# A change to a kernel

A Trainium2 kernel in Tile for eight cores. Each change is traced through the code before it is run; then its result is given, and at the end why.

## The inputs

From the reference program:

~~~python
D_MODEL = 1024
BATCH = 1
SEQ = 512
DEPTH = 1
N_META = 16
D_FF = 2816
RET_HEADS = 4
RET_DK = 256
RET_DV = 512
RET_CHUNK = 128
ATT_HEADS = 8
ATT_DH = 128
IDX_HEADS = 8
IDX_DH = 64
TOPK_MAX = 256
DSA_QBLOCK = 32
ROPE_THETA = 10000.0
EPS = 1e-6
RET_QK = RET_HEADS * RET_DK
RET_V = RET_HEADS * RET_DV
ATT_W = ATT_HEADS * ATT_DH
IDX_Q = IDX_HEADS * IDX_DH
IN_SPLITS = (RET_QK, RET_QK, RET_V, RET_V, ATT_W, ATT_W, ATT_W, IDX_Q, IDX_DH, IDX_HEADS, D_MODEL, D_MODEL)
D_IN = sum(IN_SPLITS)
kernel_name = 'hybrid_retention_dsa_macaron'
_drawn_inputs = setup_float32
def setup_float32(seed: int = 0) -> dict:
    key = jax.random.key(0)
    ks = jax.random.split(key, 16)
    f32 = jnp.float32
    def dense(k, fan_in, fan_out):
        return jax.random.normal(k, (DEPTH, fan_in, fan_out), f32) * fan_in ** -0.5
    def gain(k, shape):
        return 1.0 + 0.02 * jax.random.normal(k, shape, f32)
    return {
        'x': jax.random.normal(ks[0], (BATCH, SEQ, D_MODEL), f32),
        'meta_tokens': jax.random.normal(ks[1], (N_META, D_MODEL), f32),
        'ffn1_norm': gain(ks[2], (DEPTH, D_MODEL)),
        'ffn1_w_gate': dense(ks[3], D_MODEL, D_FF),
        'ffn1_w_up': dense(ks[4], D_MODEL, D_FF),
        'ffn1_w_down': dense(ks[5], D_FF, D_MODEL),
        'mix_norm': gain(ks[6], (DEPTH, D_MODEL)),
        'w_in': dense(ks[7], D_MODEL, D_IN),
        'w_ret_out': dense(ks[8], RET_V, D_MODEL),
        'w_att_out': dense(ks[9], ATT_W, D_MODEL),
        'w_mix_out': dense(ks[10], D_MODEL, D_MODEL),
        'ffn2_norm': gain(ks[11], (DEPTH, D_MODEL)),
        'ffn2_w_gate': dense(ks[12], D_MODEL, D_FF),
        'ffn2_w_up': dense(ks[13], D_MODEL, D_FF),
        'ffn2_w_down': dense(ks[14], D_FF, D_MODEL),
        'final_norm': gain(ks[15], (D_MODEL,)),
    }
def setup_float32(seed=0):
    import zlib
    import numpy as np
    out = dict(_drawn_inputs(seed))
    spreads = {}
    factors = {'ffn1_norm': 5.001, 'mix_norm': 3.563, 'ffn2_norm': 7.467, 'final_norm': 2.86}
    for name, (base, spread) in spreads.items():
        noise = np.random.default_rng([zlib.crc32(name.encode()), seed]).standard_normal(out[name].shape)
        drawn = base * np.exp(spread * noise) if base else spread * noise
        out[name] = __import__('jax').numpy.asarray(drawn.astype(out[name].dtype))
    for name, factor in factors.items():
        out[name] = (out[name] * factor).astype(out[name].dtype)
    return out
def setup_inputs():
    return {k: jnp.asarray(v).astype(jnp.bfloat16) for k, v in setup_float32(0).items()}
~~~

## The kernel

This version passes the check below. Parts that the changes do not touch are left out, as marked.

~~~python
import ml_dtypes
import numpy as np
import concourse.bass as bass
from concourse import mybir
from concourse.kernels.custom_comms import mesh
from concourse.kernels.custom_comms.operand import DstId, remote_transfer
from concourse.libnrt import PhysicalAddress, get_dma_mask_from_physical, logical_to_physical_core_id
BF = mybir.dt.bfloat16
HF = mybir.dt.float16
F32 = mybir.dt.float32
ALU = mybir.AluOpType
ACTF = mybir.ActivationFunctionType
AX = mybir.AxisListType
N_META = 16
SEQ = 512
T = SEQ + N_META
EPS = 1e-6
NEG = -1e30
HALVES = ((0, 256), (256, 272))
NT = (32, 34)
O_RQ, O_RK, O_RV, O_RG = 0, 1024, 2048, 4096
O_AQ, O_AK, O_AV = 6144, 7168, 8192
O_IQ, O_IK, O_IW, O_GR, O_GA = 9216, 9728, 9792, 9800, 10824
def input_shard_spec():
    c = ("core_a", "core_b", "hbm")
    return {
        "ffn1_w_gate": (None, None, c),
        "ffn1_w_up": (None, None, c),
        "ffn1_w_down": (None, c, None),
        "ffn2_w_gate": (None, None, c),
        "ffn2_w_up": (None, None, c),
        "ffn2_w_down": (None, c, None),
        "w_ret_out": (None, c, None),
    }
def _tables():
# ... lines 36 to 39 left out
    def rope(d, reps, pp):
        f = (10000.0 ** (-np.arange(0, d, 2, dtype=np.float64) / d)).astype(np.float32)
        ang = (f[:, None] * pp.astype(np.float32)[None, :]).astype(np.float64)
        return np.stack([np.tile(np.cos(ang), (reps, 1)), np.tile(np.sin(ang), (reps, 1))], 1)
# ... lines 44 to 65 left out
    pR, pa = np.arange(128) // 16, np.arange(128) % 16
# ... lines 67 to 70 left out
    for r in range(8):
        for i in range(4):
            f = np.exp(lg[pR // 2] * (own_tok[r][16 * i + pa] + 16 - 264.0))
            tdec[r, :, i] = f
            tdec[r, :, 4 + i] = f * f / 512.0
    t["pair"] = ((pa[:, None] == pa[None, :]) & (pR[:, None] // 2 == pR[None, :] // 2)).astype(np.float32)
    t["sel"] = (pa[:, None] == np.arange(16)[None, :]).astype(ml_dtypes.bfloat16)
    t["kdec"] = kdec
    t["tdec"] = tdec
    eye = np.eye(128)
    t["eyes"] = np.stack([eye, (p % 64)[:, None] == (p % 64)[None, :]], 1).astype(np.float16)
    t["trib"] = np.stack([p[None, :] >= p[:, None], eye], 1).astype(ml_dtypes.bfloat16)
    return t
def kernel(tc, ins, outs):
    nc = tc.nc
    groups = [list(range(8))]
    tabs = {k: nc.inline_tensor(np.ascontiguousarray(v), name="tab_" + k) for k, v in _tables().items()}
    pid = nc.sync.partition_id()
    pidv = nc.vector.partition_id()
    pidt = nc.tensor.partition_id()
    def xchg(out, in_, stream, rearrange=None, repeat=None, sizes=None):
        mesh.tile_mesh_einops_device(
            tc, out, in_, rearrange=rearrange, repeat=repeat, sizes=sizes, replica_groups=groups, stream=stream
        )
# ... lines 95 to 115 left out
    ):
        def acc(shape, dt=F32, name="acc"):
            return PS.tile(shape, dt, name=name, tag="acc")
        def aux(shape, dt=F32, name="aux"):
            return PX.tile(shape, dt, name=name, tag="aux")
        def tf(shape, name):
            return TM.tile(shape, F32, name=name, tag="f", bufs=7)
        def th(shape, name, dt=HF):
            return TM.tile(shape, dt, name=name, tag="h", bufs=8)
        gate = [None]
        def raw(i):
            return getattr(i, "ins", i)
        def after(inst):
            gate[0] = raw(inst)
        def order(inst, first, reason):
            tc.add_manual_dep(
                raw(inst),
                first.name,
                mybir.DependencyInfo(mybir.DependencyClass.Sync, mybir.DependencyReason.DATA),
                reason=reason,
            )
        def load(out, in_, eng=None):
            d = (eng or nc.sync).dma_start(out=out, in_=in_)
            if gate[0] is not None:
                order(d, gate[0], "pace the loads")
                gate[0] = None
            return d
        mm = nc.tensor.matmul
        TT = nc.vector.tensor_tensor
        act_fn = nc.scalar.activation
        def table(name):
            nc.scalar.preload_act_table_set(name)
        LNEXP, SILU, ARS = "natural_log_exp_and_others", "silu_and_others", "abs_reciprocal_sqrt_and_small"
        bigA = S.tile([128, 2, 8, T], BF, name="bigA", tag="A")
        xT, xsq = bigA[:, 0], bigA[:, 1]
        bigB = S.tile([128, 2, 8 * T], HF, name="bigB", tag="B")
        part1 = bigB[:, 1]
        bigC = S.tile([128, 2, 8 * T], HF, name="bigC", tag="C")
        rcv1, u1 = bigC[:, 0], bigC[:, 1]
        bigD = S.tile([128, 2, 8 * T], HF, name="bigD", tag="D")
        u2 = bigD[:, 0]
        wiq = bigD[:, 1, 0:4096].bitcast(BF).rearrange("p (k f) -> p k f", k=8)
        act1 = S.tile([128, 3 * T], HF, name="act1", tag="act")
        def region(ap, hf, k=8):
            lo, n = HALVES[hf]
            return ap[:, k * lo : k * (lo + n)]
        def half(ap, hf, k=8):
            return region(ap, hf, k).rearrange("p (k t) -> p k t", k=k)
        def blocks(ap, hf):
            return region(ap, hf).rearrange("p (R k t) -> p R k t", R=8, k=8)
        with tc.manual_schedule(engines={mybir.EngineType.PE, mybir.EngineType.Activation, mybir.EngineType.SP}):
            nrm = S.tile([32, 128], BF, name="nrm")
            nc.scalar.dma_start(out=nrm[0:8, :], in_=ins["ffn1_norm"][0].rearrange("(k p) -> k p", p=128))
            trib = S.tile([128, 2, 128], BF, name="trib")
            nc.scalar.dma_start(out=trib[:], in_=tabs["trib"][:])
            wg1 = W.tile([128, 8, 352], BF, name="wg1", tag="wg")
            wu1 = W.tile([128, 8, 352], BF, name="wu1", tag="wu")
            wd1 = W.tile([128, 3, 1024], BF, name="wd1", tag="wd")
            wgr = ins["ffn1_w_gate"][0].rearrange("(k p) f -> p k f", p=128)
            wur = ins["ffn1_w_up"][0].rearrange("(k p) f -> p k f", p=128)
            def load_gu(kk, eng):
                load(wg1[:, 2 * kk : 2 * kk + 2, :], wgr[:, 2 * kk : 2 * kk + 2, :], eng)
                load(wu1[:, 2 * kk : 2 * kk + 2, :], wur[:, 2 * kk : 2 * kk + 2, :], eng)
# ... lines 179 to 183 left out
            for kk in range(4):
                load_gu(kk, nc.sync if kk else nc.scalar)
            def load_down(wd, src):
                load(wd[:, 0:2, :], src[0:256, :].rearrange("(j p) d -> p j d", p=128))
                load(wd[32:128, 2, :], src[256:352, :])
            eyes = S.tile([128, 2, 128], HF, name="eyes")
            load(eyes[:], tabs["eyes"][:])
            for i, nm in enumerate(("mix_norm", "ffn2_norm", "final_norm")):
                v = ins[nm] if nm == "final_norm" else ins[nm][0]
                load(nrm[8 * i + 8 : 8 * i + 16, :], v.rearrange("(k p) -> k p", p=128))
            eye16, i4 = eyes[:, 0, :], eyes[:, 1, :]
            tri, eyeb = trib[:, 0, :], trib[:, 1, :]
            nc.gpsimd.memset(wd1[0:32, 2, :], 0.0)
            load_down(wd1, ins["ffn1_w_down"][0])
            win = ins["w_in"][0].rearrange("(k p) f -> p k f", p=128)
            def load_win(name, off, n, mul=None, div=1, tag=None):
                t = W.tile([128, 8, n], BF, name=name, tag=tag or name)
                idx = off if mul is None else (pid // div if div > 1 else pid) * mul + off
                load(t[:], win[:, :, bass.ds(idx, n)] if mul is not None else win[:, :, off : off + n])
                return t
            wik = W.tile([128, 8, 2, 64], BF, name="wik")
            load(wik[:, :, 0, :], win[:, :, O_IK : O_IK + 64])
            load(wik[:, :, 1, :], win[:, :, O_IK : O_IK + 64])
            rot = S.tile([128, 2, 128], HF, name="rot")
            load(rot[:], tabs["rot"][:])
            ctab = {
                "att": S.tile([128, 2, T], HF, name="c_att", tag="c_att"),
                "ret": S.tile([128, 2, T], BF, name="c_ret", tag="c_ret"),
            }
            cown = S.tile([128, 2, 64], HF, name="cown")
# ... lines 214 to 218 left out
            onesb = S.tile([128, 128], BF, name="onesb")
            nc.vector.memset(onesb[:], 1.0)
            epst = S.tile([128, 1], F32, name="epst")
            nc.vector.memset(epst[:], EPS)
            gT = S.tile([128, 32], F32, name="gT")
            def gains(i):
                return gT[:, 8 * i : 8 * i + 8]
            def gain_b(i, n):
                return gains(i).unsqueeze(2).to_broadcast([128, 8, n])
            zb = S.tile([128, 512], BF, name="zb")
            nc.vector.memset(zb[:], 0.0)
            def warm(n):
                wps = aux([128, 512], name="warm")
                for _ in range(n):
                    mm(wps[:], lhsT=onesb[:], rhs=zb[:], start=True, stop=True, skip_group_check=True)
# ... lines 234 to 237 left out
            nc.vector.tensor_copy(out=gT[:, 0:8], in_=pg[:])
            def rsqrt_act(out, in_, scale):
                return act_fn(out=out, in_=in_, func=ACTF.Abs_reciprocal_sqrt, scale=scale, bias=epst[0 : out.shape[0], :])
            table(ARS)
# ... lines 242 to 259 left out
            r1 = S.tile([128, T], F32, name="r1")
            r1b = r1[:, 256:T].rearrange("p (S t) -> p S t", S=8)
            ss1 = [aux([128, 272], name=f"ss1{hf}") for hf in range(2)]
            def ss_mm(k):
                for hf, (lo, n) in enumerate(HALVES):
                    mm(ss1[hf][:, 0:n], lhsT=onesb[:], rhs=xsq[:, k, lo : lo + n], start=k == 0, stop=k == 7)
            xown = S.tile([128, 8 * 66], BF, name="xown")
# ... lines 267 to 270 left out
            fcols = ((0, 128), (128, 128), (224, 128))
            def gate_up(j, u, wg, wu, n, post, first=acc):
                f0, fn = fcols[j]
                pp = []
                for w in (wg, wu):
                    a = first([128, 272], name="gu")
                    first = acc
                    for k in range(8):
                        last = mm(a[:, 0:n], lhsT=w[:, k, f0 : f0 + fn], rhs=u(k), start=k == 0, stop=k == 7)
                    pp.append(a)
                post(pp[0][:, 0:n], pp[1][:, 0:n])
                return last
            def swiglu(g, u, dst, dt):
                s = th([128, 272], "gs", dt)
                n = g.shape[1]
                act_fn(out=s[:, 0:n], in_=g, func=ACTF.Silu)
                TT(out=dst, in0=s[:, 0:n], in1=u, op=ALU.mult)
            def swiglu1(g, u, dst, r):
                t, s = tf([128, 272], "gr"), tf([128, 272], "gs")
                n = g.shape[1]
                TT(out=t[:, 0:n], in0=g, in1=r, op=ALU.mult)
                act_fn(out=s[:, 0:n], in_=t[:, 0:n], func=ACTF.Silu)
                TT(out=s[:, 0:n], in0=s[:, 0:n], in1=r, op=ALU.mult)
                TT(out=dst, in0=s[:, 0:n], in1=u, op=ALU.mult)
            def down(ds, wd, act, dst, n, scale):
                for d in ds:
                    a = acc([128, 272], name="dn")
                    for j in range(3):
                        mm(a[:, 0:n], lhsT=wd[:, j, d * 128 : d * 128 + 128], rhs=act[:, j, :], start=j == 0, stop=j == 2)
                    src = a[:, 0:n].rearrange("p (S t) -> p S t", S=8)
                    if d % 2 == 0:
                        last = nc.scalar.mul(out=dst[:, :, d, :], in_=src, mul=scale)
                    else:
                        last = nc.vector.tensor_scalar(out=dst[:, :, d, :], in0=src, scalar1=scale, scalar2=None, op0=ALU.mult)
                return last
            def gu1(j, first=acc):
                dst = half(act1[:], 1, 3)[:, j, :]
                return gate_up(
                    j, lambda k: u1b[:, k, :], wg1, wu1, 272, lambda g, u: swiglu1(g, u, dst, r1[:, 256:T]), first
                )
            def down1(hf, ds):
                return down(ds, wd1, half(act1[:], hf, 3), blocks(part1, hf), HALVES[hf][1], 0.5)
            def e1(hf):
                xchg(
                    region(rcv1, hf).rearrange("p (R f) -> p R f", R=8), region(part1, hf).rearrange("p (S f) -> p S f", S=8),
                    f"e1{hf}", rearrange="R p S f -> S p R f",
                )
            h1own = S.tile([128, 8, 64], F32, name="h1own")
            uown = S.tile([128, 8, 2, 64], HF, name="uown", tag="uown")
            u2o = S.tile([128, 8 * 66], HF, name="u2o")
            def reduce1(hf):
                n = 8 * NT[hf]
                hp = acc([128, 8, NT[hf]], name="hp")
                flat = hp[:].rearrange("p k t -> p (k t)")
                mm(flat, lhsT=eyeb, rhs=xo[hf].rearrange("p k t -> p (k t)"), start=True, stop=False)
                rv = region(rcv1, hf).rearrange("p (R f) -> p R f", R=8)
                for r in range(8):
                    last = mm(flat, lhsT=eye16, rhs=rv[:, r, :], start=False, stop=r == 7)
                hsq = th([128, 8, NT[hf]], "hsq", BF)
                act_fn(out=hsq[:], in_=hp[:], func=ACTF.Square)
                hg = tf([128, 8, NT[hf]], "hg")
                TT(out=hg[:], in0=hp[:], in1=gain_b(1, NT[hf]), op=ALU.mult)
                return hp, hsq, hg, last
            def finish1(hf, st):
                hp, hsq, hg, _ = st
# ... lines 336 to 339 left out
                r2 = TM.tile([128, 1, 34], F32, name="r2", tag="r2", bufs=2)
# ... lines 341 to 349 left out
            for k in range(8):
# ... lines 351 to 356 left out
                if k == 3:
                    for kk in range(4, 8):
                        ss_mm(kk)
            rsqrt_act(r1[:, 0:256], ss1[0][:, 0:256], 1.0 / 1024)
            rsqrt_act(r1b[:, :, 0:32], ss1[1][:, 0:256].rearrange("p (S t) -> p S t", S=8), 1.0 / 1024)
            rsqrt_act(r1b[:, :, 32:34], ss1[1][:, 256:272].rearrange("p (S t) -> p S t", S=8), 1.0 / 1024)
            table(SILU)
            for j in range(3):
                swiglu1(gua[j][0][:], gua[j][1][:], half(act1[:], 0, 3)[:, j, :], r1[:, 0:256])
            pg2 = aux([128, 32], BF)
            nc.tensor.transpose(pg2[:], nrm[:], eyeb[0:32, 0:32])
            nc.vector.tensor_copy(out=gT[:, 8:32], in_=pg2[:, 8:32])
            wao = S.tile([128, 8, 1024], BF, name="wao", tag="A")
            def load4(w, nm, qs):
                for q in qs:
                    sl = slice(2 * q, 2 * q + 2)
                    load(w[:, sl, :], ins[nm][0].rearrange("(k p) d -> p k d", p=128)[:, sl, :])
            gu1(0, aux)
            down1(0, range(8))
            e1(0)
            m1 = gu1(1)
            after(m1)
            wv = W.tile([128, 8, 384], BF, name="wv")
            load(wv[:, :, 0:256], win[:, :, bass.ds(pid * 256 + O_RV, 256)])
            load(wv[:, :, 256:384], win[:, :, bass.ds(pid * 128 + O_AV, 128)])
            waq = load_win("waq", O_AQ, 128, 128)
            gu1(2)
# ... lines 384 to 388 left out
            e1(1)
            def u2c(hf, k, meta=False):
                v = blocks(u2, hf)[:, :, k, :]
                return v if meta or hf == 0 else v[:, :, 0:32]
            pend = []
            def flush():
                q = pend[:]
                pend.clear()
                for f in q:
                    f()
            def proj(w, hf, meta=False, name="pj"):
                a = acc([128, 272], name=name)
                n = 272 if meta and hf else 256
                for k in range(8):
                    last = mm(a[:, 0:n], lhsT=w(k), rhs=u2c(hf, k, meta), start=k == 0, stop=k == 7)
                proj.last = last
                flush()
                return a[:, 0:n]
            def tabv(ap, hf, meta):
                if hf == 0:
                    return ap[:, 0:256].rearrange("p (R t) -> p R t", R=8)
                v = ap[:, 256:528].rearrange("p (R t) -> p R t", R=8)
                return v if meta else v[:, :, 0:32]
            def b3(ap):
                return ap.rearrange("p (R t) -> p R t", R=8)
            def evac16(a):
                n = a.shape[1]
                x = th([128, 272], "x16")
                nc.scalar.copy(out=x[:, 0:n], in_=a)
                return x[:, 0:n]
            def rope_rot(out, x16, cos, sin, ridx, mout=None):
                n = x16.shape[1]
                def go():
                    p = aux([128, 272], name="rotp")
                    mm(p[:, 0:n], lhsT=rot[:, ridx, :], rhs=x16, start=True, stop=True)
                    t1, t2 = th([128, 272], "rt1"), th([128, 272], "rt2")
                    TT(out=b3(t1[:, 0:n]), in0=b3(x16), in1=cos, op=ALU.mult)
                    TT(out=b3(t2[:, 0:n]), in0=b3(p[:, 0:n]), in1=sin, op=ALU.mult)
                    if mout is None:
                        TT(out=out, in0=t1[:, 0:n], in1=t2[:, 0:n], op=ALU.add)
                    else:
                        for o, sl in ((out, slice(0, 32)), (mout, slice(32, 34))):
                            TT(out=b3(o), in0=b3(t1[:, 0:n])[:, :, sl], in1=b3(t2[:, 0:n])[:, :, sl], op=ALU.add)
                pend.append(go)
            ikown = S.tile([128, 64], HF, name="ikown")
            ikall = S.tile([128, 8, 64], HF, name="ikall", tag="ikT")
            kv = S.tile([128, 512 + 656], HF, name="kv", tag="kv")
            nc.gpsimd.memset(kv[:, 1040:1168], 0.0)
            aqT = S.tile([128, SEQ], HF, name="aqT")
            vR = S.tile([128, 4, 256], BF, name="vR")
            vRm = S.tile([16, 256], BF, name="vRm")
            def do_ak(hf):
                a = proj(lambda k: wak[:, k, :], hf, meta=True)
                ct = ctab["att"]
                o = 512 * hf
                rope_rot(
                    kv[:, o : o + 256], evac16(a), tabv(ct[:, 0, :], hf, True), tabv(ct[:, 1, :], hf, True), 0,
                    mout=kv[:, 768:784] if hf else None,
                )
# ... lines 448 to 482 left out
            def do_aq(hf):
                a = proj(lambda k: waq[:, k, :], hf)
                ct = ctab["att"]
                lo = HALVES[hf][0]
                rope_rot(aqT[:, lo : lo + 256], evac16(a), tabv(ct[:, 0, :], hf, False), tabv(ct[:, 1, :], hf, False), 0)
            qkb = S.tile([128, 2, 2, T], BF, name="qkb", tag="c_idx")
            qk = qkb[:, 0]
            def do_rqk(w, dst, hf, meta):
                lo = HALVES[hf][0]
                xx = []
# ... lines 493 to 511 left out
            rgT = S.tile([128, 2, SEQ], BF, name="rgT", tag="rgT")
            gt = S.tile([128, 2, SEQ], BF, name="gt")
            def do_rg(hf):
                lo = HALVES[hf][0]
                for m in range(2):
                    a = proj(lambda k: wrg[:, k, m * 128 : m * 128 + 128], hf)
                    act_fn(out=rgT[:, m, lo : lo + 256], in_=a, func=ACTF.Silu)
            def do_gates(hf):
                lo = HALVES[hf][0]
                for m in range(2):
                    a = proj(lambda k: wgt[:, k, m, :], hf)
                    act_fn(out=gt[:, m, lo : lo + 256], in_=a, func=ACTF.Tanh, scale=0.5)
            kvall = S.tile([128, 8 * 1168], HF, name="kvall", tag="C")
            kvh = [kvall[:, 0:4096].rearrange("p (R f) -> p R f", R=8), kvall[:, 4096:9344].rearrange("p (R f) -> p R f", R=8)]
            qown = S.tile([128, 8, 2, 32], HF, name="qown")
            gown = S.tile([128, 8, 4, 32], BF, name="gown")
            iqT = S.tile([128, 4, 2, 64], HF, name="iqT")
            nc.gpsimd.memset(iqT[:], 0.0)
            dgw = S.tile([128, 4, 128], HF, name="dgw", tag="dgw")
            iqs = {}
            def iq_a():
# ... lines 533 to 553 left out
                wsel = S.tile([128, 4], F32, name="wsel")
# ... lines 555 to 561 left out
                def go():
                    pq2 = aux([128, 4, 64], name="pq2")
                    mm(
                        pq2[:].rearrange("p m t -> p (m t)"), lhsT=rot[:, 1, :], rhs=iqr[:].rearrange("p m t -> p (m t)"),
                        start=True, stop=True,
                    )
                    it1, it2 = th([128, 4, 64], "it1"), th([128, 4, 64], "it2")
                    TT(out=it1[:], in0=iqr[:], in1=cown[:, 0:1, :].to_broadcast([128, 4, 64]), op=ALU.mult)
                    TT(out=it2[:], in0=pq2[:], in1=cown[:, 1:2, :].to_broadcast([128, 4, 64]), op=ALU.mult)
                    for b in range(2):
                        sl = slice(64 * b, 64 * b + 64)
                        TT(out=iqT[sl, :, b, :], in0=it1[sl], in1=it2[sl], op=ALU.add)
                pend.append(go)
            sc = [None]
            def score_pair(m, sms_):
                sm = acc([128, SEQ], name="sm")
                mm(sm[:], lhsT=iqT[:, m, :, :].rearrange("p b t -> p (b t)"), rhs=ikall[:].rearrange("p R (h t) -> p h R t", h=2), start=True, stop=True)
                rl = th([128, SEQ], "rl")
                act_fn(out=rl[:], in_=sm[:], func=ACTF.Relu)
                sms_.append(rl)
            def combine(m, rl):
                if m == 0:
                    sc[0] = acc([128, SEQ], name="sc")
                mm(sc[0][:], lhsT=dgw[:, m, :], rhs=rl[:], start=m == 0, stop=m == 3)
            msk = S.tile([128, SEQ], F32, name="msk")
            def topk():
                sfull = S.tile([128, SEQ], F32, name="sfull", tag="sfull")
                TT(out=sfull[:], in0=sc[0][:], in1=mask[:], op=ALU.add)
                wk = [S.tile([128, 256], F32, name=f"wk{i}") for i in range(2)]
                nc.vector.tensor_copy(out=wk[0][0:64, :], in_=sfull[0:64, 0:256])
                nc.vector.tensor_copy(out=wk[0][64:128, :], in_=sfull[64:128, 256:512])
                tops = S.tile([128, 16, 8], F32, name="tops")
# ... lines 594 to 598 left out
                tb = S.tile([64, 128], F32, name="tb")
                nc.vector.tensor_copy(out=tb[:], in_=tops[64:128, :, :].rearrange("p a b -> p (a b)"))
                thr = S.tile([128, 1], F32, name="thr")
                tmx = S.tile([64, 128], F32, name="tmx")
# ... lines 603 to 610 left out
            mask = S.tile([128, SEQ], F32, name="mask", tag="mask")
            load(mask[:], tabs["mask"][bass.ds(pid, 1)].rearrange("o p k -> (o p) k"))
            wqk = W.tile([128, 8, 256], BF, name="wqk", tag="wg")
# ... lines 614 to 628 left out
            wgt = W.tile([128, 8, 2, 128], BF, name="wgt")
            load(wgt[:, :, 0, :], win[:, :, bass.ds(pid * 128 + O_GR, 128)])
            load(wgt[:, :, 1, :], win[:, :, bass.ds(pid * 128 + O_GA, 128)])
            kdec = S.tile([128, 5], F32, name="kdec")
            load(kdec[:], tabs["kdec"][bass.ds(pid // 2, 1)].rearrange("o p c -> (o p) c"))
            tdec = S.tile([128, 8], F32, name="tdec")
            pairm = S.tile([128, 128], F32, name="pairm")
            load(pairm[:], tabs["pair"][:])
            sel = S.tile([128, 16], BF, name="sel")
            load(sel[:], tabs["sel"][:])
            load(tdec[:], tabs["tdec"][bass.ds(pid, 1)].rearrange("o p c -> (o p) c"))
            wro = W.tile([128, 2, 1024], BF, name="wro", tag="wd")
            load(wro[:], ins["w_ret_out"][0].rearrange("(j p) d -> p j d", p=128))
            load4(wao, "w_att_out", range(2, 4))
            wmx = S.tile([128, 8, 1024], BF, name="wmx", tag="B")
            wg2 = W.tile([128, 8, 352], BF, name="wg2", tag="wg")
            wu2 = W.tile([128, 8, 352], BF, name="wu2", tag="wu")
# ... lines 646 to 658 left out
            def send_q():
                xchg(
                    qown[:], aqT[:].rearrange("p (h f) -> p h f", h=2), "qx", rearrange="R p h (S t) -> S p R h t",
                    sizes=dict(S=8, t=32),
                )
# ... lines 664 to 668 left out
            sTm = S.tile([16, SEQ], BF, name="sTm")
            yg = S.tile([128, 2, 4, 8, 16], BF, name="yg", tag="yg")
            ysq = S.tile([128, 2, 4, 8, 16], BF, name="ysq", tag="ysq")
            part5 = S.tile([128, 4, 1024], BF, name="part5", tag="P")
            rcv5 = S.tile([128, 4, 1024], BF, name="rcv5", tag="D")
            slot = (pidt % 2, 1 - pidt % 2)
            def kq(o, m, lo, hi):
                return qkb[:, bass.ds(slot[o], 1), m, lo:hi].rearrange("p o t -> p (o t)")
            def ret_scores():
                for jt in range(4):
# ... lines 679 to 682 left out
                    st = S.tile([128, SEQ - q0], BF, name=f"sT{jt}")
# ... lines 684 to 690 left out
            def ret_y(m):
                y = acc([128, SEQ], name="yret")
                for jt in range(4):
                    mm(y[:, jt * 128 : SEQ], lhsT=vR[:, jt, m * 128 : m * 128 + 128], rhs=sT[jt][:], start=jt == 0, stop=False)
                mm(y[:], lhsT=vRm[:, m * 128 : m * 128 + 128], rhs=sTm[:], start=False, stop=True)
                perm = lambda ap, h: ap[:, 256 * h : 256 * h + 256].rearrange("p (S j a) -> p S j a", S=8, j=2)
                operm = lambda ap, h: ap[:, m, 2 * h : 2 * h + 2].rearrange("p j S a -> p S j a")
                yc = th([128, SEQ], "yc", BF)
                nc.scalar.copy(out=yc[:], in_=y[:])
                for h in range(2):
                    act_fn(out=operm(ysq, h), in_=perm(y[:], h), func=ACTF.Square)
                    TT(out=operm(yg, h), in0=perm(yc[:], h), in1=perm(rgT[:, m, :], h), op=ALU.mult)
            s5 = S.tile([128, 4], F32, name="s5")
            r5 = S.tile([128, 4], F32, name="r5")
            def ret_sums():
                ps5 = aux([128, 4], name="ps5")
                for i in range(4):
                    for m in range(2):
                        mm(
                            ps5[:, i : i + 1], lhsT=ysq[:, m, i].rearrange("p S a -> p (S a)"), rhs=onesb[:, 0:1],
                            start=m == 0, stop=m == 1, skip_group_check=True,
                        )
                nc.vector.tensor_copy(out=s5[:], in_=ps5[:])
                xchg(r5[:], s5[:], "s5", rearrange="R (S a) i -> S (R a) i", sizes=dict(S=8, a=16))
            def ret_out(i, dve):
                for h in range(2):
                    a = acc([128, 512], name="ro")
                    for m in range(2):
                        mm(
                            a[:], lhsT=yg[:, m, i].rearrange("p S a -> p (S a)"), rhs=wro[:, m, h * 512 : h * 512 + 512],
                            start=m == 0, stop=m == 1,
                        )
                    if dve[h]:
                        nc.vector.tensor_copy(out=part5[:, i, h * 512 : h * 512 + 512], in_=a[:])
                    else:
                        nc.scalar.copy(out=part5[:, i, h * 512 : h * 512 + 512], in_=a[:])
            def ret_send():
                xchg(rcv5[:], part5[:], "r5", rearrange="R (S a) i d -> S (R a) i d", sizes=dict(S=8, a=16))
            def q_of(h):
                return qown[:, h, :, :].rearrange("p h t -> p (h t)")
            sc_att = 128.0 ** -0.5
            mx = S.tile([128, 4], F32, name="mx")
            nmx = S.tile([128, 4], F32, name="nmx")
            rsum = S.tile([128, 4], F32, name="rsum")
            rinv = S.tile([128, 4], F32, name="rinv")
# ... lines 736 to 753 left out
            def att_exp(m):
                pe = th([128, T], "pe")
                act_fn(
                    out=pe[:], in_=sms[m][:], func=ACTF.Exp, scale=sc_att, bias=nmx[:, m : m + 1],
                    accum_out=rsum[:, m : m + 1],
                )
                nc.vector.reciprocal(out=rinv[:, m : m + 1], in_=rsum[:, m : m + 1])
                dg = TM.tile([128, 128], HF, name="dg", tag="dg", bufs=4)
                nc.vector.tensor_scalar(out=dg[:], in0=eye16, scalar1=rinv[:, m : m + 1], scalar2=None, op0=ALU.mult)
                pes.append(pe)
                dgs.append(dg)
            def att_pt(m):
# ... lines 766 to 776 left out
                ptms = TM.tile([16, 128], HF, name="ptms", tag="ptms", bufs=4)
# ... lines 778 to 796 left out
            sst = S.tile([128, 4], F32, name="sst")
            rst = S.tile([128, 4, 1], F32, name="rst")
            dr = S.tile([128, 4, 16], BF, name="dr")
            pyx = {"r": [None, None]}
            ya = S.tile([128, 8, 64], BF, name="ya", tag="dgw")
            mg1 = S.tile([128, 8, 64], F32, name="mg1", tag="c_ret")
            mg2 = S.tile([128, 8, 64], F32, name="mg2", tag="sfull")
            mg = S.tile([128, 8, 64], BF, name="mg", tag="ikT")
            def ret_norm():
                pn = aux([128, 4], name="pn")
                mm(pn[:], lhsT=pairm[:], rhs=r5[:], start=True, stop=True)
                TT(out=sst[:], in0=pn[:], in1=tdec[:, 4:8], op=ALU.mult)
                t = S.tile([128, 4], F32, name="lnt")
                act_fn(out=t[:], in_=sst[:], func=ACTF.Ln, bias=epst[:, :])
                act_fn(out=rst[:, :, 0], in_=t[:], func=ACTF.Exp, scale=-0.5)
                TT(out=rst[:, :, 0], in0=rst[:, :, 0], in1=tdec[:, 0:4], op=ALU.mult)
                TT(
                    out=dr[:], in0=sel[:].unsqueeze(1).to_broadcast([128, 4, 16]),
                    in1=rst[:].to_broadcast([128, 4, 16]), op=ALU.mult,
                )
            def ret_sum(h):
                pyx["r"][h] = acc([128, 4, 64], name="pyr")
                for d in range(4 * h, 4 * h + 4):
                    for i in range(4):
                        mm(
                            pyx["r"][d // 4][:, d % 4, 16 * i : 16 * i + 16], lhsT=rcv5[:, i, d * 128 : d * 128 + 128],
                            rhs=dr[:, i, :], start=True, stop=True, skip_group_check=True,
                        )
            def att_out(m):
                nc.vector.tensor_copy(out=ya[:, 2 * m : 2 * m + 2, :], in_=pyy[0][:, 2 * m : 2 * m + 2, :])
                def go(half=(0, 1)):
                    if m == 0:
                        pyx["a"] = [acc([128, 4, 64], name="pya") for _ in range(2)]
                    order = [(k, d) for k in (2 * m, 2 * m + 1) for d in range(8) if d // 4 in half]
                    for k, d in order:
                            mm(
                                pyx["a"][d // 4][:, d % 4, :], lhsT=wao[:, k, d * 128 : d * 128 + 128], rhs=ya[:, k, :],
                                start=k == 0 and d % 4 == 0, stop=k == 7, skip_group_check=True,
                            )
                return go
# ... lines 837 to 854 left out
            sms = [S.tile([128, T], F32, name=f"sms{i}", tag=("c_idx", "c_att", "uown", "kT")[i]) for i in range(4)]
            for m in range(4):
                nc.scalar.copy(out=sms[m][:, SEQ:T], in_=pmeta[:, m, :])
            m0 = S.tile([128, 4], F32, name="m0")
# ... lines 859 to 872 left out
            wd2 = W.tile([128, 3, 1024], BF, name="wd2", tag="wd")
# ... lines 874 to 895 left out
            def gated(out, q, which, src):
                ks = slice(2 * q, 2 * q + 2)
                nc.vector.scalar_tensor_tensor(
                    out=out[:, ks], in0=gown[:, ks, which : which + 2, :].rearrange("p k h t -> p k (h t)"), scalar=1.0,
                    in1=pyx[src][q // 2][:, 2 * (q % 2) : 2 * (q % 2) + 2], op0=ALU.add, op1=ALU.mult,
                )
            def merged(q):
                ks = slice(2 * q, 2 * q + 2)
                TT(out=mg[:, ks], in0=mg1[:, ks], in1=mg2[:, ks], op=ALU.add)
# ... lines 905 to 921 left out
            PIECES = ((0, 16), (32, 32), (16, 16))
            h2 = S.tile([128, 8, 64], F32, name="h2", tag="rgT")
            sizes = [64 * n for _, n in PIECES]
            u3 = [S.tile([128, f], HF, name=f"u3_{i}", tag=t) for i, (f, t) in enumerate(zip(sizes, ("kv", "P", "qT")))]
            act2 = S.tile([128, 3 * 512], BF, name="act2", tag="act")
            part7 = [S.tile([128, f], BF, name=f"part7_{i}", tag=t) for i, (f, t) in enumerate(zip(sizes, ("yg", "C", "ysq")))]
            rcv7 = [S.tile([128, f], BF, name=f"rcv7_{i}", tag=t) for i, (f, t) in enumerate(zip(sizes, ("c_ret", "A", "sfull")))]
            base = [0, 16, 48]
            def piece(ap, i, per):
                b, n = base[i], PIECES[i][1]
                return ap[:, per * b : per * (b + n)]
            h2q = th([128, 8, 64], "h2q", BF)
            r3o = S.tile([128, 64], F32, name="r3o")
            r3 = S.tile([128, 8, 64], F32, name="r3", tag="c_att")
            u3o = [TM.tile([128, 8, 32], HF, name="u3o", tag="u3o", bufs=3) for _ in range(3)]
            ps3 = aux([128, 64], name="ps3")
            def own_h2(i):
                o, n = PIECES[i]
                sl = slice(o, o + n)
                nc.vector.scalar_tensor_tensor(
                    out=h2[:, :, sl], in0=pm[:, :, sl], scalar=0.5, in1=h1own[:, :, sl], op0=ALU.mult, op1=ALU.add
                )
                act_fn(out=h2q[:, :, sl], in_=h2[:, :, sl], func=ACTF.Square)
            def own_u3(i):
                o, n = PIECES[i]
                return TT(out=u3o[i][:, :, 0:n], in0=h2[:, :, o : o + n], in1=gain_b(2, n), op=ALU.mult)
            def send_u3(i):
                o, n = PIECES[i]
                xchg(
                    u3[i][:].rearrange("p (R k t) -> p R k t", R=8, k=8), u3o[i][:, :, 0:n], f"u3{i}",
                    repeat="R p k t -> S p R k t",
                )
# ... lines 954 to 968 left out
            def swiglu2(i, g, u, dst):
                o, n = PIECES[i]
                r = r3[:, :, o : o + n]
                t, w, s = tf([128, 8, n], "gr"), tf([128, 8, n], "gw"), tf([128, 8, n], "gs")
                cols = lambda ap: ap.rearrange("p (R t) -> p R t", R=8)
                TT(out=t[:], in0=cols(g), in1=r, op=ALU.mult)
                act_fn(out=s[:], in_=t[:], func=ACTF.Silu)
                TT(out=w[:], in0=cols(u), in1=r, op=ALU.mult)
                flush()
                late.append(lambda: TT(out=cols(dst), in0=s[:], in1=w[:], op=ALU.mult))
            late = []
            def flush():
                while late:
                    late.pop()()
            def gu2(i, j):
                n = PIECES[i][1]
                v = u3[i][:].rearrange("p (R k t) -> p R k t", R=8, k=8)
                a = piece(act2[:], i, 24).rearrange("p (j t) -> p j t", j=3)
                return gate_up(j, lambda k: v[:, :, k, :], wg2, wu2, 8 * n, lambda g, u: swiglu2(i, g, u, a[:, j, :]))
            def down2(i, ds):
                flush()
                n = PIECES[i][1]
                a = piece(act2[:], i, 24).rearrange("p (j t) -> p j t", j=3)
                return down(ds, wd2, a, part7[i][:].rearrange("p (S k t) -> p S k t", S=8, k=8), 8 * n, 1.0)
            def e7(i):
                r = lambda ap: ap.rearrange("p (S f) -> p S f", S=8)
                xchg(r(rcv7[i][:]), r(part7[i][:]), f"e7{i}", rearrange="R p S f -> S p R f")
            def reduce2(i):
                o, n = PIECES[i]
                sl = slice(o, o + n)
                z = acc([128, 8, n], name="z")
                rv = rcv7[i][:].rearrange("p (R f) -> p R f", R=8)
                for r in range(8):
                    mm(z[:].rearrange("p k t -> p (k t)"), lhsT=eyeb, rhs=rv[:, r, :], start=r == 0, stop=r == 7)
                h3 = tf([128, 8, n], "h3")
                nc.vector.scalar_tensor_tensor(out=h3[:], in0=z[:], scalar=0.5, in1=h2[:, :, sl], op0=ALU.mult, op1=ALU.add)
                h3q = th([128, 8, n], "h3q", BF)
                act_fn(out=h3q[:], in_=h3[:], func=ACTF.Square)
                h3g = tf([128, 8, n], "h3g")
                TT(out=h3g[:], in0=h3[:], in1=gain_b(3, n), op=ALU.mult)
                return h3q, h3g
            def finish2(i, st):
                o, n = PIECES[i]
                h3q, h3g = st
                pz = aux([128, n], name="pz")
                for k in range(8):
                    mm(pz[:], lhsT=onesb[:], rhs=h3q[:, k, :], start=k == 0, stop=k == 7)
                rz = TM.tile([128, 1, n], F32, name="rz", tag="r2", bufs=2)
                rsqrt_act(rz[:, 0, :], pz[:], 1.0 / 1024)
                yb = th([128, 2, n, 4], "yb", BF)
                TT(
                    out=yb[:].rearrange("p h t j -> p j h t"), in0=h3g[:].rearrange("p (j h) t -> p j h t", h=2),
                    in1=rz[:].unsqueeze(1).to_broadcast([128, 4, 2, n]), op=ALU.mult,
                )
                return yb
            def send_y(i, yb):
                o, n = PIECES[i]
                yt = acc([4 * n, 256], name="yt")
                for h in range(2):
                    mm(
                        yt[:, 128 * h : 128 * h + 128], lhsT=yb[:, h].rearrange("p t j -> p (t j)"), rhs=eyeb, start=True,
                        stop=True, skip_group_check=True,
                    )
                yo = TM.tile([4 * n, 256], BF, name="yo", tag="yo", bufs=2)
                send_y.last = nc.vector.tensor_copy(out=yo[:], in_=yt[:])
                yall = S.tile([4 * n, 8, 256], BF, name=f"yall{i}", tag=("D", "B", "yall2")[i])
                xchg(yall[:], yo[:], f"y8{i}", repeat="R p f -> S p R f")
                return yall
            def store(i, yall):
                o, n = PIECES[i]
                ov = outs[0][0].rearrange("(h R t) (j d) -> h R (t j) d", h=2, R=8, j=4)[o // 32]
                a = 4 * (o % 32)
                load(ov[:, a : a + 4 * n, :].rearrange("R q d -> q R d"), yall[:])
            for j in range(3):
                gu2(0, j)
            gu2(1, 0)
            down2(0, range(8))
            e7(0)
            gu2(1, 1)
            gu2(1, 2)
            s0 = reduce2(0)
            down2(1, range(8))
            e7(1)
            for j in range(3):
                gu2(2, j)
            table(ARS)
            s1 = reduce2(1)
            down2(2, range(2))
            y0 = finish2(0, s0)
            down2(2, range(2, 8))
            e7(2)
            y1 = finish2(1, s1)
            a0 = send_y(0, y0)
# ... lines 1062 to 1071 left out
~~~

## The check

Each version is built for the chip and then run in the instruction-level simulator with its race detector on. The run must end, and the outputs must be finite and agree with the reference within bounds. A version can fail by a data race, a semaphore race, a deadlock, NaN or inf, wrong values, a read of memory that it has not written, or a refusal by the build. The simulator fills memory that was never written with NaN and refuses most reads of bytes that still belong to an earlier tile. Tile gives a tile its slot at its first write; tiles of one tag take their slots in the order in which the code first writes them, while other ready work may be reordered; a deadlock over slots is found when the kernel is built.

## Change 1, to the kernel above

~~~diff
--- before.py
+++ after.py
@@ -74,12 +74,13 @@
             tdec[r, :, i] = f
             tdec[r, :, 4 + i] = f * f / 512.0
     t["pair"] = ((pa[:, None] == pa[None, :]) & (pR[:, None] // 2 == pR[None, :] // 2)).astype(np.float32)
-    t["sel"] = (pa[:, None] == np.arange(16)[None, :]).astype(ml_dtypes.bfloat16)
     t["kdec"] = kdec
     t["tdec"] = tdec
     eye = np.eye(128)
     t["eyes"] = np.stack([eye, (p % 64)[:, None] == (p % 64)[None, :]], 1).astype(np.float16)
-    t["trib"] = np.stack([p[None, :] >= p[:, None], eye], 1).astype(ml_dtypes.bfloat16)
+    t["trib"] = np.concatenate([p[None, :] >= p[:, None], eye, (p % 16)[:, None] == np.arange(16)[None, :]], 1).astype(
+        ml_dtypes.bfloat16
+    )
     return t
 def kernel(tc, ins, outs):
     nc = tc.nc
@@ -166,7 +167,7 @@
         with tc.manual_schedule(engines={mybir.EngineType.PE, mybir.EngineType.Activation, mybir.EngineType.SP}):
             nrm = S.tile([32, 128], BF, name="nrm")
             nc.scalar.dma_start(out=nrm[0:8, :], in_=ins["ffn1_norm"][0].rearrange("(k p) -> k p", p=128))
-            trib = S.tile([128, 2, 128], BF, name="trib")
+            trib = S.tile([128, 272], BF, name="trib")
             nc.scalar.dma_start(out=trib[:], in_=tabs["trib"][:])
             wg1 = W.tile([128, 8, 352], BF, name="wg1", tag="wg")
             wu1 = W.tile([128, 8, 352], BF, name="wu1", tag="wu")
@@ -192,7 +193,7 @@
                 v = ins[nm] if nm == "final_norm" else ins[nm][0]
                 load(nrm[8 * i + 8 : 8 * i + 16, :], v.rearrange("(k p) -> k p", p=128))
             eye16, i4 = eyes[:, 0, :], eyes[:, 1, :]
-            tri, eyeb = trib[:, 0, :], trib[:, 1, :]
+            tri, eyeb, sel = trib[:, 0:128], trib[:, 128:256], trib[:, 256:272]
             nc.gpsimd.memset(wd1[0:32, 2, :], 0.0)
             load_down(wd1, ins["ffn1_w_down"][0])
             win = ins["w_in"][0].rearrange("(k p) f -> p k f", p=128)
@@ -303,6 +304,34 @@
                     else:
                         last = nc.vector.tensor_scalar(out=dst[:, :, d, :], in0=src, scalar1=scale, scalar2=None, op0=ALU.mult)
                 return last
+            def by_tokens(act, b):
+                return act.rearrange("p (S t) -> p S t", S=8)[:, :, 16 * b : 16 * b + 16]
+            def down_t(bs, wd, act, dst, scale, w=512):
+                for b in bs:
+                    for c in range(0, 1024, w):
+                        a = acc([128, w], name="dt")
+                        for j in range(3):
+                            mm(a[:], lhsT=by_tokens(act[:, j, :], b), rhs=wd[:, j, c : c + w], start=j == 0, stop=j == 2)
+                        if (c // w) % 2 == 0:
+                            last = nc.scalar.mul(out=dst[:, b, c : c + w], in_=a[:], mul=scale)
+                        else:
+                            last = nc.vector.tensor_scalar(
+                                out=dst[:, b, c : c + w], in0=a[:], scalar1=scale, scalar2=None, op0=ALU.mult
+                            )
+                return last
+            def scatter_rows(rcv, part, stream):
+                xchg(rcv, part, stream, rearrange="R (S a) b d -> S (R a) b d", sizes=dict(S=8, a=16))
+            def sum_rows(out, rcv, first):
+                nb = rcv.shape[1]
+                for k in range(8):
+                    for b in range(nb):
+                        last = mm(
+                            out[:, k, 16 * b : 16 * b + 16], lhsT=rcv[:, b, k * 128 : k * 128 + 128], rhs=sel,
+                            start=first, stop=k == 7 and b == nb - 1 or first, skip_group_check=True,
+                        )
+                return last
+            def rows(ap):
+                return ap.rearrange("p (b d) -> p b d", d=1024)
             def gu1(j, first=acc):
                 dst = half(act1[:], 1, 3)[:, j, :]
                 return gate_up(
@@ -311,6 +340,8 @@
             def down1(hf, ds):
                 return down(ds, wd1, half(act1[:], hf, 3), blocks(part1, hf), HALVES[hf][1], 0.5)
             def e1(hf):
+                if hf == 0:
+                    return scatter_rows(rows(region(rcv1, 0)), rows(region(part1, 0)), "e10")
                 xchg(
                     region(rcv1, hf).rearrange("p (R f) -> p R f", R=8), region(part1, hf).rearrange("p (S f) -> p S f", S=8),
                     f"e1{hf}", rearrange="R p S f -> S p R f",
@@ -324,7 +355,9 @@
                 flat = hp[:].rearrange("p k t -> p (k t)")
                 mm(flat, lhsT=eyeb, rhs=xo[hf].rearrange("p k t -> p (k t)"), start=True, stop=False)
                 rv = region(rcv1, hf).rearrange("p (R f) -> p R f", R=8)
-                for r in range(8):
+                if hf == 0:
+                    last = sum_rows(hp, rows(region(rcv1, 0)), False)
+                for r in range(8 if hf else 0):
                     last = mm(flat, lhsT=eye16, rhs=rv[:, r, :], start=False, stop=r == 7)
                 hsq = th([128, 8, NT[hf]], "hsq", BF)
                 act_fn(out=hsq[:], in_=hp[:], func=ACTF.Square)
@@ -372,7 +405,7 @@
                     sl = slice(2 * q, 2 * q + 2)
                     load(w[:, sl, :], ins[nm][0].rearrange("(k p) d -> p k d", p=128)[:, sl, :])
             gu1(0, aux)
-            down1(0, range(8))
+            down_t(range(2), wd1, half(act1[:], 0, 3), rows(region(part1, 0)), 0.5)
             e1(0)
             m1 = gu1(1)
             after(m1)
@@ -634,8 +667,6 @@
             tdec = S.tile([128, 8], F32, name="tdec")
             pairm = S.tile([128, 128], F32, name="pairm")
             load(pairm[:], tabs["pair"][:])
-            sel = S.tile([128, 16], BF, name="sel")
-            load(sel[:], tabs["sel"][:])
             load(tdec[:], tabs["tdec"][bass.ds(pid, 1)].rearrange("o p c -> (o p) c"))
             wro = W.tile([128, 2, 1024], BF, name="wro", tag="wd")
             load(wro[:], ins["w_ret_out"][0].rearrange("(j p) d -> p j d", p=128))
@@ -811,7 +842,7 @@
                 act_fn(out=rst[:, :, 0], in_=t[:], func=ACTF.Exp, scale=-0.5)
                 TT(out=rst[:, :, 0], in0=rst[:, :, 0], in1=tdec[:, 0:4], op=ALU.mult)
                 TT(
-                    out=dr[:], in0=sel[:].unsqueeze(1).to_broadcast([128, 4, 16]),
+                    out=dr[:], in0=sel.unsqueeze(1).to_broadcast([128, 4, 16]),
                     in1=rst[:].to_broadcast([128, 4, 16]), op=ALU.mult,
                 )
             def ret_sum(h):
@@ -985,21 +1016,18 @@
                 v = u3[i][:].rearrange("p (R k t) -> p R k t", R=8, k=8)
                 a = piece(act2[:], i, 24).rearrange("p (j t) -> p j t", j=3)
                 return gate_up(j, lambda k: v[:, :, k, :], wg2, wu2, 8 * n, lambda g, u: swiglu2(i, g, u, a[:, j, :]))
-            def down2(i, ds):
+            def down2(i, w=512):
                 flush()
                 n = PIECES[i][1]
                 a = piece(act2[:], i, 24).rearrange("p (j t) -> p j t", j=3)
-                return down(ds, wd2, a, part7[i][:].rearrange("p (S k t) -> p S k t", S=8, k=8), 8 * n, 1.0)
+                return down_t(range(n // 16), wd2, a, rows(part7[i][:]), 1.0, w)
             def e7(i):
-                r = lambda ap: ap.rearrange("p (S f) -> p S f", S=8)
-                xchg(r(rcv7[i][:]), r(part7[i][:]), f"e7{i}", rearrange="R p S f -> S p R f")
+                scatter_rows(rows(rcv7[i][:]), rows(part7[i][:]), f"e7{i}")
             def reduce2(i):
                 o, n = PIECES[i]
                 sl = slice(o, o + n)
                 z = acc([128, 8, n], name="z")
-                rv = rcv7[i][:].rearrange("p (R f) -> p R f", R=8)
-                for r in range(8):
-                    mm(z[:].rearrange("p k t -> p (k t)"), lhsT=eyeb, rhs=rv[:, r, :], start=r == 0, stop=r == 7)
+                sum_rows(z, rows(rcv7[i][:]), True)
                 h3 = tf([128, 8, n], "h3")
                 nc.vector.scalar_tensor_tensor(out=h3[:], in0=z[:], scalar=0.5, in1=h2[:, :, sl], op0=ALU.mult, op1=ALU.add)
                 h3q = th([128, 8, n], "h3q", BF)
@@ -1042,20 +1070,19 @@
             for j in range(3):
                 gu2(0, j)
             gu2(1, 0)
-            down2(0, range(8))
+            down2(0)
             e7(0)
             gu2(1, 1)
             gu2(1, 2)
             s0 = reduce2(0)
-            down2(1, range(8))
+            down2(1)
             e7(1)
             for j in range(3):
                 gu2(2, j)
             table(ARS)
             s1 = reduce2(1)
-            down2(2, range(2))
             y0 = finish2(0, s0)
-            down2(2, range(2, 8))
+            down2(2, 256)
             e7(2)
             y1 = finish2(1, s1)
             a0 = send_y(0, y0)
~~~

### Trace

1. The hunks, in order:
   - `_tables`: "sel" goes; "trib" becomes a [128, 272] bf16 table whose columns 256..271 hold the (p % 16 == a) selector.
   - The `trib` tile becomes [128, 272].
   - `tri, eyeb, sel` become column slices of `trib`.
   - New helpers `by_tokens`, `down_t` (tag "acc", [128, w] fp32), `scatter_rows`, `sum_rows`, `rows`.
   - `e1(0)` goes through `scatter_rows` on stream "e10".
   - `reduce1(0)` goes through `sum_rows(..., False)`.
   - `down1(0, range(8))` becomes `down_t(range(2), ...)`.
   - The separate `sel` tile and its load are removed.
   - `ret_norm` reads the `sel` slice.
   - `down2`, `e7` and `reduce2` take the row form.
   - The tail calls `down2(2, 256)` once, after `finish2(0, s0)`.

2. Table. Concatenating [128,128] bool, [128,128] float and [128,16] bool along axis 1 gives [128,272], cast to bf16. `p` is bound in left-out lines, but the printed `(p % 64)[:, None] == (p % 64)[None, :]` fills a 128-row stack beside `eye`, so it is a 128-vector. The old `sel` used `pa = np.arange(128) % 16`, which makes the values equal if `p` is `arange(128)`. `nc.scalar.dma_start(out=trib[:], in_=tabs["trib"][:])` writes all 272 columns, and it stands before every printed reader. The DMA shapes agree.

3. Names. `sel` is now an AP. `sel.unsqueeze(1).to_broadcast([128, 4, 16])` starts from the [128,16] shape that `sel[:]` gave, and `eyeb` is already used as such a slice. Any left-out use of `trib` by three indices cannot be seen.

4. Half 0, producer. `half(act1[:], 0, 3)` is [128, 3, 256]. For j=0, b=0, `by_tokens` views 256 as S=8, t=32 and takes t 0..15, giving [128, 8, 16], or M=128. `wd[:, j, 0:512]` is the moving operand, and the output is [128,512] fp32, exactly 2048 bytes. Trips: (b0,c0) ScalarE, (b0,c512) VectorE, (b1,c0) ScalarE, (b1,c512) VectorE. Each closes three matmuls with start at j=0 and stop at j=2. Output row S*16+a holds token 16b+a of owner S. The destination is `rows(region(part1, 0))`: 2048 elements as b=2, d=1024, all written.

5. Does the third slab double-count? `fcols` third entry starts at 224 while slab 1 ends at 256, so 32 features repeat. `nc.gpsimd.memset(wd1[0:32, 2, :], 0.0)` zeroes those contraction rows, and the contraction index is still the partition after the swap of operands. No double count arises for `wd1`. For `wd2` the load is in left-out lines; the operand's partition meaning is unaltered.

6. Is the strided stationary operand legal? For n=32 the lhsT pattern is partition, [32, 8], [1, 16]. It steps partitions only in dim 0, within the multi-dimensional operand form described by the Trainium skill's page "SBUF — State Buffer". A stationary operand with two unmerged free dims is not printed elsewhere, while `rhs=v[:, :, k, :]` shows one on the moving side. The skill's TensorE page makes fast weight load automatic and bounds a column step; it does not say what happens with a two-step pattern. This remains a small build risk. For n=16 the slice is contiguous. Types are fp16 against bf16, as `mm` already paired `wd` and `act1` with the sides exchanged.

7. Half 0, exchange. `"R (S a) b d -> S (R a) b d"` with S=8, a=16 sends 16 rows to each peer and fills 8 × 16 = 128 receiver rows, 2048 columns each: all of `region(rcv1, 0)`. The shape of the pattern matches `ret_send`, whose free dims are also two. Streams stay distinct: "e10" was the old name for hf=0 and is used once. No receive bytes stay unwritten.

8. Half 0, reduction. `hp` is [128,8,32], 1024 bytes in one bank. The identity matmul `start=True, stop=False` covers all 256 columns, clears the bank's bits and then sets them. `sum_rows` runs k=0,b=0 into columns 0..15, k=3,b=1 into 112..127, and k=7,b=1 into 240..255, all with start False. Could one overwrite rather than add? The skill's PSUM page says a matmul without `first_mm` adds where the bit is set, and no `first_mm` falls between in this bank; every column was set. So each column receives xo plus the sum over R of its row, once.

9. Is the group still open at the read? `stop` comes only at k=7, b=1, on 16 columns. The PSUM page says `last_mm` has no observable effect on the chip. Those matmuls carry `skip_group_check=True`; the opening one does not. `ret_y` already adds to partial columns in an open group, but closes on full width. The bookkeeping for a partial close is not printed, so this leaves some uncertainty, though no arithmetic fault. `last` is bound by `sum_rows`, and the following loop has 0 trips, so the returned tuple is complete.

10. Second FFN. Pieces 16, 32, 16 give part7 lengths 1024, 2048, 1024, hence `rows` of b = 1, 2, 1, equal to `n // 16`. `act2` columns are (R t) by `cols`, which agrees with `by_tokens`. `rcv7` has the same lengths. For `reduce2`, `first` is True: every matmul has start and stop. Does a later start destroy earlier columns? It clears bits, not data, and each column set is one complete K=128 product, so nothing accumulates later. For n=32: 16 matmuls into disjoint 16-column sets, 256 columns in all. For n=16: 8 matmuls into 128. Every element read by `h3` is written.

11. Tail and `flush`. The last VectorE multiply of `gu2(2, 2)` sits in `late`. It was emitted at `down2(2, range(2))`; now it comes at the start of `down2(2, 256)`, still before the matmuls reading `act2` piece 2. Between, `finish2(0, s0)` allocates "aux", "r2" and "h" tiles but no "f" tile. At that point "f" holds the pending `w` and `s`, h3g(0), and h3, h3g of piece 1: five of 7. `finish2(0)` takes only piece 0 values as its data, so a cycle is unlikely. With w=256, c = 0, 256, 512, 768 alternates engines 0,1,0,1, and covers all 1024 columns.

12. Neighbours on the queues. Each acc tile of `down_t` is read by one engine before its slot returns, and Tile orders that; ScalarE and VectorE work there on different acc tiles, hence different banks. Removing `load(sel[:], ...)` from SP removes one DMA whose reader now depends on `trib`; the pace gate is consumed by the first load after `after(...)`, which is `wv` for `m1`, untouched. For gates set near the removed load, the left-out lines hide them, but the following load would carry the edge.

13. Weighing. No printed line yields a wrong index, unwritten byte or cycle. The riskiest new access is `sum_rows` adding into partial columns of `hp`; the full-width identity matmul with `start=True` closes it by setting every bit first. Lesser doubts are the two-step stationary operand and the partial `stop`. The forecast is that the version will pass.

Verdict before the run: it passes the check (chance of passing: 80 in 100).

### Result

The version was refused by the build.

~~~text
AssertionError: matmul: the stationary operand (lhsT) lowers to [[1584, 128], [32, 8], [1, 16]], which must be a [K, M] pattern with exactly one free dimension (got 3 dims including the partition dim); slice or rearrange lhsT so its free dims merge (the compiler back end: "RHS AP can only have one free dimension")
~~~

## Trying a fix

The build wants one free dimension in `lhsT` and got [32, 8], [1, 16]. The row of 1584 is `act1`, 3 * 528, so the call is `down_t` on half 0. Its columns stand as owner S, then 32 tokens; `by_tokens` takes 16 of each 32, so S steps 32 over runs of 16 and cannot merge. Step 6 left this as a small risk. `down2(1)` has the same slip in `act2`, since that piece has n = 32; pieces with n = 16 merge. A repair can supply 128 adjacent columns per block, still in order S * 16 + a. Only the last multiply of `swiglu1` and `swiglu2` writes these columns, so storing them there as (b S a) needs no extra copy, and `by_tokens` becomes a plain slice.

~~~diff
--- before.py
+++ after.py
@@ -287,5 +287,5 @@
                 act_fn(out=s[:, 0:n], in_=g, func=ACTF.Silu)
                 TT(out=dst, in0=s[:, 0:n], in1=u, op=ALU.mult)
-            def swiglu1(g, u, dst, r):
+            def swiglu1(g, u, dst, r, view=lambda ap: ap):
                 t, s = tf([128, 272], "gr"), tf([128, 272], "gs")
                 n = g.shape[1]
@@ -293,5 +293,5 @@
                 act_fn(out=s[:, 0:n], in_=t[:, 0:n], func=ACTF.Silu)
                 TT(out=s[:, 0:n], in0=s[:, 0:n], in1=r, op=ALU.mult)
-                TT(out=dst, in0=s[:, 0:n], in1=u, op=ALU.mult)
+                TT(out=dst, in0=view(s[:, 0:n]), in1=view(u), op=ALU.mult)
             def down(ds, wd, act, dst, n, scale):
                 for d in ds:
@@ -306,5 +306,7 @@
                 return last
             def by_tokens(act, b):
-                return act.rearrange("p (S t) -> p S t", S=8)[:, :, 16 * b : 16 * b + 16]
+                return act[:, 128 * b : 128 * b + 128]
+            def block_cols(ap):
+                return ap.rearrange("p (b S a) -> p S b a", S=8, a=16)
             def down_t(bs, wd, act, dst, scale, w=512):
                 for b in bs:
@@ -396,5 +398,8 @@
             table(SILU)
             for j in range(3):
-                swiglu1(gua[j][0][:], gua[j][1][:], half(act1[:], 0, 3)[:, j, :], r1[:, 0:256])
+                swiglu1(
+                    gua[j][0][:], gua[j][1][:], block_cols(half(act1[:], 0, 3)[:, j, :]), r1[:, 0:256],
+                    lambda ap: ap.rearrange("p (S b a) -> p S b a", S=8, a=16),
+                )
             pg2 = aux([128, 32], BF)
             nc.tensor.transpose(pg2[:], nrm[:], eyeb[0:32, 0:32])
@@ -1007,5 +1012,6 @@
                 TT(out=w[:], in0=cols(u), in1=r, op=ALU.mult)
                 flush()
-                late.append(lambda: TT(out=cols(dst), in0=s[:], in1=w[:], op=ALU.mult))
+                split = lambda ap: ap.rearrange("p R (b a) -> p R b a", a=16)
+                late.append(lambda: TT(out=block_cols(dst), in0=split(s[:]), in1=split(w[:]), op=ALU.mult))
             late = []
             def flush():
~~~

Each stationary operand is now [row, 128], [1, 128], and column b * 128 + S * 16 + a holds the token that the old view chose, so the rows of `down_t` stay in order. `ret_y` already runs `TT` over a [128, 8, 2, 16] view, and half 1 of `act1` keeps its layout for `down1`. No tile grows. The remaining risks are the size-1 b at n = 16 and the group of `hp`, opened with the check on and closed on part of its columns. Chance of passing: 80 in 100.

The patched version stopped with an error in the simulator.

~~~text
concourse.bass_interp.WorkerFailure: Worker process crashed during simulation: 1 (exit code 1), 2 (exit code 1), 3 (exit code 1), 4 (exit code 1), 5 (exit code 1), 6 (exit code 1), 7 (exit code 1), 8 (exit code 1)
Worker 1 raised RuntimeError: Attempt to read from psum tensor hp_423 but that data is in the middle of an accumulation group.
(The other workers' errors are in this exception's `raised`, and on stderr.)
~~~

### A second try, on top of the first

The first fault is gone: the build took every stationary operand, and a fault that it hid now shows. The message names `hp_423`, read by `Square` in `reduce1` while its group is open. For half 0 the identity matmul opens the group over 256 columns with `start=True, stop=False`. Before the change, r == 7 closed those 256 columns with `stop=True`. `sum_rows` stops only at k == 7, b == 1, on columns 240..255, under `skip_group_check=True`, and the group is still open at the read. Step 9 left this partial close in doubt. A repair can close the full width, as half 1 does: one checked matmul of the zeros in `zb`, the sole stop, adds nothing to the sums. `reduce2` passes `True` and completes each column set, so it needs no such close.

~~~diff
--- before.py
+++ after.py
@@ -330,5 +330,5 @@
                         last = mm(
                             out[:, k, 16 * b : 16 * b + 16], lhsT=rcv[:, b, k * 128 : k * 128 + 128], rhs=sel,
-                            start=first, stop=k == 7 and b == nb - 1 or first, skip_group_check=True,
+                            start=first, stop=first, skip_group_check=True,
                         )
                 return last
@@ -359,5 +359,6 @@
                 rv = region(rcv1, hf).rearrange("p (R f) -> p R f", R=8)
                 if hf == 0:
-                    last = sum_rows(hp, rows(region(rcv1, 0)), False)
+                    sum_rows(hp, rows(region(rcv1, 0)), False)
+                    last = mm(flat, lhsT=eyeb, rhs=zb[:, 0:n], start=False, stop=True)
                 for r in range(8 if hf else 0):
                     last = mm(flat, lhsT=eye16, rhs=rv[:, r, :], start=False, stop=r == 7)
~~~

The opening and the closing matmul now cover the same 256 columns through `flat`, as before the change, and the 16 partial ones between them neither start nor stop. All bits are set by then, so the zeros are added and `last` is the last writer of `hp`. `zb` is written early and holds 512 columns. What remains is a later fault in the second FFN or in the exchanges, which the simulator had not reached. Chance of passing: 82 in 100.

The patched version passed the check.

The run confirms both repairs together for the check; the patched version was not run on a chip. Adjacent block columns cure the refusal, and the full-width stop closes the group without changing a sum. The row form of the change is kept; half 0 takes one more matmul, over 256 columns. That matmul only adds zeros, so the second repair satisfies the simulator's check and leaves what a chip would compute for `hp` as it was. "`hp_423`, read by `Square`" reads too much into the message, which names no reader: `TT` reads `hp` too.

## Why change 1 failed

Two rules decide. By the build's message, a stationary operand has one free dimension; free dims merge when the outer step equals the inner count times the inner step. Before the change, `down` sliced `wd` into one run of 128 columns for `lhsT`, and the activations were the moving operand.

By the second run, the simulator wants a group closed before its tile is read. Half 0 used to close it through `flat`, on all the columns that the identity matmul had opened. On trn2 `last_mm` has no observable effect, as the Trainium skill's page "PSUM — Partial Sum Buffer" states, so this second objection concerns the group's bookkeeping and not the sums.

On a chip. The build refuses this version, so no program exists and nothing reaches a chip.

The trace in hindsight. Step 6 went wrong. It found the exact pattern, "[32, 8], [1, 16]", then judged it by the partition rule of the SBUF page: "It steps partitions only in dim 0". That rule limits where partitions come from; it does not set how many free dims a stationary operand may have. The step cited a moving operand, `rhs=v[:, :, k, :]`, and left "a small build risk", which step 13 then counted as a lesser doubt.

The printed code gave a sign: stationary slices such as `yg[:, m, i].rearrange("p S a -> p (S a)")` and `iqT[:, m, :, :].rearrange("p b t -> p (b t)")` are merged to one free dim before they become `lhsT`, while the moving side keeps several.

Step 9 named the other fault before any run, in the close of `hp`, and was right that the arithmetic holds. It even noted that `ret_y` closes on full width, yet the forecast set the doubt aside. The refusal by the build hid it until the first patch let the simulator run.

To carry over. When a change moves a sliced activation from `rhs` to `lhsT`, write out its step and count pairs and check that the free dims merge into one: the outer step must equal inner count times inner step. When it splits an accumulation into partial columns, check also that a group opened by a `start` with the group check on is closed by a `stop` with the check on before the tile is read, since the simulator refuses the read otherwise.
